# A change to a kernel

A Trainium2 kernel in raw Bass. Each change is traced through the code before it is run; then its result is given, and at the end why.

## The inputs

From the reference program:

~~~python
D_MODEL = 1024
BATCH = 1
SEQ = 256
DEPTH = 1
MEM_LEN = 256
HEAD_DIM = 64
LRU_WIDTH = D_MODEL // 2
LRU_BLOCKS = 8
LRU_BLOCK_W = LRU_WIDTH // LRU_BLOCKS
CONV_W = 4
LRU_C = 8.0
MOBA_HEADS = 4
MOBA_WIDTH = MOBA_HEADS * HEAD_DIM
MOBA_BLOCK = 256
MOBA_TOPK = 3
Q_CHUNK = 128
MEM_HEADS = 4
MEM_WIDTH = MEM_HEADS * HEAD_DIM
MIX_WIDTH = LRU_WIDTH + MOBA_WIDTH + MEM_WIDTH
IN_WIDTH = 2 * LRU_WIDTH + 3 * MOBA_WIDTH + MEM_WIDTH
D_FF = ((8 * D_MODEL // 3 + 127) // 128) * 128
NORM_EPS = 1e-6
DEPTH_2 = 2
CONV_DIM = 512
CONV_WIDTH = 3
NSA_HEADS = 8
NSA_GROUPS = 2
HEADS_PER_GROUP = NSA_HEADS // NSA_GROUPS
ROT_DIM = HEAD_DIM // 4
ROPE_THETA = 500000.0
CMP_BLOCK = 32
CMP_STRIDE = 16
CMP_HIDDEN = 256
SLC_BLOCK = 64
N_SELECT = 16
WINDOW = 512
MEM_HEAD_DIM = 128
D_FF_2 = 2816
Q_BLOCK = 128
EPS = 1e-6
NEG = -1e30
BIG = 1e30
MIX_IN = 3 * CONV_DIM + NSA_HEADS * HEAD_DIM + 6 * NSA_GROUPS * HEAD_DIM + 3 * NSA_HEADS + MEM_HEADS * MEM_HEAD_DIM + 3 * D_MODEL
def setup_inputs(seed=0):
    out = dict(first_inputs(seed))
    for name, value in second_inputs(seed + 1).items():
        if name != "x":
            out[name + "_2"] = value
    return out
def setup_inputs(seed=0):
    import zlib
    import numpy as np
    out = dict(_drawn_inputs(seed))
    spreads = {}
    factors = {'ffn1_norm': 3.093,
     'mix_norm': 3.153,
     'mem_norm': 8.0,
     'lru_a_b': 55.08,
     'lru_x_b': 46.236,
     'moba_q_norm': 8.0,
     'moba_k_norm': 8.0,
     'mem_q_norm': 8.0,
     'mem_k_norm': 8.0,
     'ffn2_norm': 10.843,
     'mem_norm_2': 39.869,
     'cmp_pos_k_2': 64.0,
     'cmp_k_b1_2': 200.0,
     'cmp_v_b1_2': 200.0,
     'lru_conv_b': 4.967,
     'ffn1_norm_pre_2': 38.467,
     'ffn1_norm_post_2': 55.275,
     'mix_norm_post_2': 30.786,
     'cmp_pos_v_2': 8.0,
     'cmp_k_w1_2': 8.0,
     'cmp_k_w2_2': 8.0,
     'cmp_v_w1_2': 8.0,
     'cmp_v_w2_2': 8.0,
     'w_branch_nsa_2': 6.361,
     'ffn2_norm_pre_2': 44.349,
     'ffn2_norm_post_2': 64.0,
     'conv_w_2': 4.635,
     'w_branch_conv_2': 4.719}
    for name, (base, spread) in spreads.items():
        noise = np.random.default_rng([zlib.crc32(name.encode()), seed]).standard_normal(out[name].shape)
        drawn = base * np.exp(spread * noise) if base else spread * noise
        out[name] = __import__('jax').numpy.asarray(drawn.astype(out[name].dtype))
    for name, factor in factors.items():
        out[name] = (out[name] * factor).astype(out[name].dtype)
    return out
~~~

## The kernel

This version passes the check below. Parts that the changes do not touch are left out, as marked.

~~~python
from contextlib import ExitStack
import numpy as np
import concourse.bass as bass
from concourse import mybir
F32 = mybir.dt.float32
F32R = mybir.dt.float32r
I32 = mybir.dt.int32
ALU = mybir.AluOpType
ACT = mybir.ActivationFunctionType
AX_X = mybir.AxisListType.X
P = 128
T = 256
TT = T // P
D = 1024
KD = D // P
D_FF = 2816
LAYERS = 2
# ... lines 18 to 22 left out
HD = 64
# ... lines 24 to 30 left out
CMP_HIDDEN = 256
CMP_PAIRS = CMP_BLOCK // 2
GROUPS = 2
# ... lines 34 to 39 left out
UNIT = 2048
RING = 3
CHUNK = 256
CHUNKS = D_FF // CHUNK
FFN_UNITS = 3 * CHUNKS
# ... lines 45 to 48 left out
B1_UNITS = B1_FFN2 + FFN_UNITS
L_FFN1 = 0
L_MEM = L_FFN1 + FFN_UNITS
L_CONV = L_MEM + 4
L_KV, L_Q, L_KVS, L_QMEM, L_STEPS = L_CONV + 6, L_CONV + 7, L_CONV + 9, L_CONV + 11, L_CONV + 13
L_MERGE = [L_STEPS + k for k in (0, 3, 6, 7)] + [L_STEPS + k for k in range(8, 16)]
L_CMP = (L_STEPS + 1, L_STEPS + 4)
L_EXACT = [n + half for n in L_CMP for half in range(2)]
L_BR = L_STEPS + 16
L_OUT = L_BR + 6
# ... lines 59 to 64 stand in the diff
F_MERGE = [21, 24, 29, 32] + list(range(34, 42))
F_CMP, F_HID, F_ROT, F_KCVC, F_FILLS = (22, 27), (26, 31), (23, 25, 28, 30), 33, 42
assert F1_FILLS % 3 == 0 and F_FILLS % 3 == 0
S1_GATE, S1_SMALL = 0, 8
S1_HEADS = {"q": 4, "k": 5, "mem_k": 6, "mem_q": 7}
S_GATE, S_GATE_T, S_PLAIN, S_ROT, S_HID, S_KCVC, S_SMALL = 0, 1, 2, (4, 5, 7, 8), (6, 9), 10, 11
# ... lines 71 to 76 stand in the diff
CONV_STEP = 3
CONV_FREE = 8
def merge_parts(p):
# ... lines 80 to 82 left out
    first = 4 + 2 * t
# ... lines 84 to 87 left out
    at = 0
# ... lines 89 to 100 left out
class Section:
    def __init__(self, layer=None):
        self.layer = layer
    def at(self, first, per_layer, k):
        return k if self.layer is None else self.layer * per_layer + (first + k)
    def unit(self, n):
# ... lines 107 to 114 stand in the diff
        return self.at(F1_FILLS, F_FILLS, f)
def wait(eng, sem, value):
    if not isinstance(value, int) or value > 0:
        eng.wait_ge(sem, value)
class Steps:
    def __init__(self, eng, sem, first, per_layer):
        self.eng, self.sem, self.totals = eng, sem, (first, per_layer)
    def enter(self, sec):
        self.sec, self.n = sec, 0
# ... lines 124 to 134 left out
class Job:
    def __init__(self, q, k, v, bias, scale, keys, causal, m, row, tile, first, last, factor=None):
        self.q, self.k, self.v, self.bias, self.scale = q, k, v, bias, scale
        self.keys, self.causal, self.m, self.row = keys, causal, m, row
        self.tile, self.first, self.last, self.factor = tile, first, last, factor
# ... lines 140 to 150 left out
    def pt_width(self):
        return T * self.key_tiles - sum(self.span(kt) for kt in range(self.key_tiles))
def build(nc, stream, b1_params, l_params, post_in, x_in, xT_in, mem1_in, mem1T_in, mem2_in, mem2T_in, pos_in, const_in, alibi_in, out):
    with ExitStack() as ctx:
        plan = {"at": -(-nc.sbuf_base // 64) * 64}
        def room(size):
            start = plan["at"]
            plan["at"] += -(-size // 32) * 32
            assert plan["at"] <= nc.sbuf_usable_end, plan["at"]
            return start
        def place(name, shape, start, dtype=F32):
            return nc.alloc_sbuf_tensor_at(name, shape, dtype, offset=start).ap()
        def new(name, shape, dtype=F32):
            return place(name, shape, room(4 * int(np.prod(shape[1:]))), dtype)
        raw = new("raw", [P, RING, UNIT])
# ... lines 166 to 172 stand in the diff
        heads1 = place("heads1", [P, TT, 16, HD], r_scaled)
        rot = place("rot", [P, TT, 16, HD], r_scaled)
        params = new("params", [P, max(B1P_N, LP_N)])
        plan["at"] = X_AT
        xT_hi = new("xT_hi", [P, KD, T], F32R)
        xT_lo = new("xT_lo", [P, KD, T], F32R)
        post = new("post", [P, D])
        r_memk = room(4096)
        memkT = place("memkT", [P, 4, T], r_memk)
        lru_y = place("lru_y", [P, LRU_TILES, T], r_memk)
        memv = new("memv", [P, TT, 512])
        r_big = room(24576)
# ... lines 185 to 237 left out
        hid = [new(f"hid{c}", [P, 2, GROUPS * N_CMP]) for c in range(2)]
        kcT = new("kcT", [P, GROUPS * N_CMP])
        vc = new("vc", [P, GROUPS, HD])
        gates = new("gates", [P, TT, GATES])
        pos_i = new("pos_i", [P, TT], I32)
        angle = new("angle", [P, 6, TT * ROT])
        trig = new("trig", [P, 2, TT, ROT])
        sums = new("sums", [P, 32])
        var = new("var", [P, 32])
        rstd = new("rstd", [P, 32])
        ysums = new("ysums", [P, 2 * TT])
        neg_half = new("neg_half", [P, 32])
        minus_one = new("minus_one", [P, LRU_TILES])
        norm_eps = new("norm_eps", [P, TT])
        half_rstd = new("half_rstd", [P, TT])
        norm_row = new("norm_row", [P, T])
# ... lines 254 to 260 stand in the diff
            return const[:, at:at + n]
        def b1p(name):
            at, n = B1P[name]
# ... lines 264 to 271 left out
            return ctx.enter_context(nc.psum_tensor(name, [P, 4, 512], F32))
        acc = psum("acc")
        work = psum("work")
# ... lines 275 to 280 stand in the diff
        sq_ready, pow_asked, pow_ready = sem("sq_ready"), sem("pow_asked"), sem("pow_ready")
        xs_ready, xT_ready = sem("xs_ready"), sem("xT_ready")
        xhi_ready, xlo_ready = sem("xhi_ready"), sem("xlo_ready")
# ... lines 284 to 298 left out
        values_done, tile_hi, tile_lo = sem("values_done"), sem("tile_hi"), sem("tile_lo")
# ... lines 300 to 388 left out
        def sums_ready(eng, sec, r, n, i, c):
            if i == 0:
                eng.wait_ge(sum0_ready, sec.at(3, 3, r + 1))
            elif c == 1:
                eng.wait_ge(unit_used, sec.unit(n + 1))
            elif r == 1:
                eng.wait_ge(unit_used, sec.unit(n))
            else:
                eng.wait_ge(sum1_ready, sec.at(2, 2, r // 2 + 1))
        def exact(sec, n):
            return sec.layer is not None and n in L_EXACT
# ... lines 400 to 413 left out
        def first_part(tile, h):
            return tile[:, UNIT // 2 * h:UNIT // 2 * (h + 1)]
        def turned_bank(r, k=0):
            return acc[:, r, :] if k == 2 else (work[:, 2, :], work[:, 3, :], acc[:, 0, :], acc[:, 1, :])[r]
        def x_gain(sec, k):
            return (b1p if sec.layer is None else lp)("g_x")[:, KD * (k - k // 2):KD * (k - k // 2) + KD]
# ... lines 420 to 424 left out
        def _(sp):
            def load(n, trip=0):
# ... lines 427 to 435 stand in the diff
                sp.dma_start(first_part(raw[:, 0, :], h), first_part(stream[0], h)).then_inc((first_landed, landed[0])[h], 16)
            load(1)
            for i in range(TT):
                sp.dma_start(x[:, i, :], x_in[P * i:P * i + P, :]).then_inc(x_loaded[i], 16)
            load(2)
            sp.dma_start(params[:, KD * 3:B1P_N], b1_params[:, KD * 3:B1P_N]).then_inc(params_loaded, 16)
# ... lines 442 to 454 stand in the diff
                    sp.wait_ge(x_ready, 12 * (1 + LAYERS) - 3 + 2 * i + c)
                    sp.dma_start(out[P * i:P * i + P, cols(c)], x[:, i, cols(c)]).then_inc(stored, 16)
            sp.wait_ge(stored, 64)
        @block.gpsimd
        def _(pool):
# ... lines 460 to 496 left out
            for layer in range(LAYERS):
                for k, place in enumerate([both] + mem_norm + [post_norm[0], x_norm[0], post_norm[1], x_norm[1]] + post_norm + [both] + post_norm):
                    root(Section(layer), k, place)
        @block.scalar
# ... lines 501 to 510 stand in the diff
                    act.wait_ge(unit_used, sec.unit(n - RING + 1))
                    act.wait_ge(landed[s], sec.landed(n))
                nc.scalar.activation(hi[:, s, begin:end], raw[:, s, begin:end], ACT.Copy).then_inc(hi_ready if end == UNIT else hi_piece, 1)
            def load_post(sec, r):
                act.dma_start(post, post_in[bass.ds(sec.layer * 3 + r, 1)].to_broadcast([P, D])).then_inc(post_loaded, 16)
            def x_squares(sec, r, i):
                for c in range(2):
                    if sec.layer is None and r == -1:
# ... lines 519 to 547 left out
            def first_split_high(h):
                act.wait_ge((first_landed, landed[0])[h], 16)
# ... lines 550 to 553 left out
                if h == 1:
                    ins.then_inc(hi_ready, 1)
            def mem_row_out(sec):
                act.wait_ge(spread_turned, mem_row_at(sec))
                nc.scalar.activation(mem_row, work[:, 3, 0:T], ACT.Copy, scale=ROOT_D).then_inc(row_ready, 1)
            def row_out(sec, k):
                act.wait_ge(spread_turned, row_at(sec, k))
                nc.scalar.activation(norm_row, work[:, 2, 0:T], ACT.Copy, scale=ROOT_D).then_inc(row_ready, 1)
# ... lines 562 to 566 left out
            def ffn(sec, u0, k, begin=None, mem_gain=None, more=True, middle=None):
# ... lines 568 to 571 left out
                def high_h(j, n, trip=0):
                    act.wait_ge(h_ready, c0 + j + 1)
                    if n is not None:
                        act.wait_ge(unit_used, sec.unit(n + 1) + trip * RING)
                    nc.scalar.activation(hT_hi.rearrange("p f t -> p (f t)"), h_sb, ACT.Copy).then_inc(hThi_ready, 1)
                def tile_silu_out(i):
# ... lines 578 to 580 left out
                    else:
                        act.wait_ge(unit_used, sec.unit(u0 + 2))
# ... lines 583 to 591 left out
                else:
# ... lines 593 to 598 left out
                    nc.scalar.activation(hT_hi.rearrange("p f t -> p (f t)"), work[:, 3, :], ACT.Copy).then_inc(hThi_ready, 1)
# ... lines 600 to 627 left out
                nc.scalar.activation(hT_last[0].rearrange("p f t -> p (f t)"), h_sb, ACT.Copy).then_inc(hThi_ready, 1)
# ... lines 629 to 638 left out
            def by_unit(sec, f, n, trip=0):
                act.wait_ge(unit_used, sec.unit(n + 1) + trip * RING)
# ... lines 641 to 649 left out
            def copy_out(bank, dst, func=ACT.Copy):
                nc.scalar.activation(dst, bank, func).then_inc(evac_done, 1)
# ... lines 652 to 659 left out
            def copy_pT(sec, n, job):
                act.wait_ge(pT_ready, sec.at(*JOBS, n + 1))
                if probs(sec, n) is probT:
                    wait(act, values_done, sec.at(*PAIRS, n // 2))
                r, w = job.rows(0), job.pt_width()
                nc.scalar.activation(probs(sec, n)[0:r, n % 2, 0:w], score_bank(n)[0:r, 0:w], ACT.Copy).then_inc(pT_copied, 1)
            def high_tile(sec, n, job):
                if job.tile_done:
                    act.wait_ge(values_done, sec.at(*PAIRS, n // 2 + 1))
                    nc.scalar.activation(tile_dst(sec, job.tile)[0], tile_bank(sec, job.tile), ACT.Copy).then_inc(tile_hi, 1)
# ... lines 670 to 706 left out
            for w in range(2):
                bank = by_unit(sec, F1_LRU_X + w, B1_LRU_X + w)
                nc.scalar.activation(lru_in[:, 2 * w:2 * w + 2, CONV_W - 1:], bank.rearrange("p (c t) -> p c t", c=2),
                                     ACT.Copy).then_inc(evac_done, 1)
# ... lines 711 to 715 left out
            for w in range(4):
                bank = by_small(sec, F1_GATE + w, S1_GATE + w)
                dst, bias = (lru_r, b1p("a_b")) if w < 2 else (lru_i, b1p("x_b"))
# ... lines 719 to 722 left out
            def head_out(name):
                kind = HEADS[name]
# ... lines 725 to 740 left out
            for i in range(TT):
                bank = by_rows(sec, F1_VC, B1_VC + 1, i, 2)
                nc.scalar.activation(v_sb[:, i, :, :].rearrange("p s n -> p (s n)"), bank[:, 0:T], ACT.Copy)
                nc.scalar.activation(heads1[:, i, 8:12, :].rearrange("p h d -> p (h d)"), bank[:, T:2 * T],
                                     ACT.Copy).then_inc(evac_done, 1)
# ... lines 746 to 768 left out
            for c in range(0, LRU_TILES, 2):
                act.wait_ge(lruy_ready, c // 2 + 1)
                nc.scalar.activation(mix_hi[:, c:c + 2, :], lru_y[:, c:c + 2, :], ACT.Copy).then_inc(lruhi_ready, 1)
# ... lines 772 to 785 left out
            for layer in range(LAYERS):
# ... lines 787 to 813 left out
                for c in range(2):
                    for g in range(GROUPS):
                        part = bank[HD * g:HD * g + HD, T * c:T * c + T]
# ... lines 817 to 831 left out
                for i in range(TT):
                    bank = by_rows(sec, F_KVS, L_KVS + 1, i, 2).rearrange("p (s kv g d) -> p s kv g d", s=2, kv=2, g=GROUPS)
                    dst = rot[:, i, 8:16, :].rearrange("p (s g u) d -> p s g u d", s=2, g=GROUPS)
                    for u in range(2):
                        nc.scalar.activation(dst[:, :, :, u, :], bank[:, :, 0, :, :], ACT.Copy)
                    nc.scalar.activation(v_sb[:, i, :, :].rearrange("p s (g d) -> p s g d", g=GROUPS),
                                         bank[:, :, 1, :, :], ACT.Copy).then_inc(evac_done, 1)
# ... lines 839 to 847 left out
                def step_work(kind, k):
                    if kind == "merge":
                        split_high(sec, L_MERGE[k] + 2)
                        if k < 2:
                            split_high(sec, L_CMP[k] + 2)
                        merge_out(k)
                    elif kind == "cmp":
                        split_high(sec, L_CMP[k] + 3)
                        copy_out(by_unit(sec, F_CMP[k], L_CMP[k] + 1)[:, 0:CMP_HIDDEN], cmp_rows[k])
                    elif kind == "hid":
                        bank = by_small(sec, F_HID[k], S_HID[k])
                        for t in range(2):
                            ins = nc.scalar.activation(hid[k][:, t, :], bank[:, GROUPS * N_CMP * t:GROUPS * N_CMP * (t + 1)],
                                                       ACT.Gelu_apprx_tanh, bias=lp(("k_b1", "v_b1")[k])[:, t:t + 1])
                        ins.then_inc(evac_done, 1)
                    elif kind == "rot":
                        copy_out(by_small(sec, F_ROT[k], S_ROT[k]), pair(headT, k))
                    else:
                        bank = by_small(sec, F_KCVC, S_KCVC)
                        nc.scalar.activation(kcT, bank[:, 0:GROUPS * N_CMP], ACT.Copy)
                        copy_out(bank[0:N_CMP, T:T + GROUPS * HD], vc[0:N_CMP, :, :].rearrange("p g d -> p (g d)"))
                def sigmoid(b):
                    g = merge[:, KD * T * b:KD * T * (b + 1)]
                    nc.scalar.activation(g, g, ACT.Sigmoid).then_inc(gate_ready, 1)
# ... lines 872 to 880 stand in the diff
                        if end == 2 * KD:
                            if w == CONV_FREE:
                                act.wait_ge(convlo_ready, layer + 1)
                            merge_out(w)
                    if p == CONV_STEP:
                        nc.scalar.activation(br_hi[0], conv_y, ACT.Copy).then_inc(convhi_ready, 1)
# ... lines 887 to 902 left out
                for c in range(4):
                    act.wait_ge(merged_ready, layer * 4 + c + 1)
                    nc.scalar.activation(pair(merged_hi, c), pair(merged, c), ACT.Copy).then_inc(mhi_ready, 1)
# ... lines 906 to 916 left out
                ffn(sec, L_FFN2, 1, more=layer + 1 < LAYERS)
                post_sums(sec, 2, L_UNITS - 1, 0)
                if layer + 1 < LAYERS:
                    act.wait_ge(params_loaded, 16 * (3 + layer))
                    tile_x_high(Section(layer + 1), 0, 0)
                post_sums(sec, 2, L_UNITS - 1, 1)
                if layer + 1 < LAYERS:
                    split_high(sec, L_UNITS + 1)
        @block.vector
        def _(dve):
# ... lines 927 to 938 stand in the diff
                    dve.wait_ge(hi_ready, sec.unit(n + 1))
                else:
                    dve.wait_ge(hi_piece, sec.at(*PIECES, count))
                ins = nc.vector.tensor_tensor(lo[:, s, begin:end], raw[:, s, begin:end], hi[:, s, begin:end].bitcast(F32), ALU.subtract)
                if end == UNIT:
                    ins.then_inc(lo_ready, 1)
# ... lines 945 to 973 left out
            def first_split_low(h):
                dve.wait_ge((first_hi, hi_ready)[h], 2 - h)
                nc.vector.tensor_tensor(first_part(lo[:, 0, :], h), first_part(raw[:, 0, :], h), first_part(hi[:, 0, :], h).bitcast(F32),
                                        ALU.subtract).then_inc((first_lo, lo_ready)[h], 1)
# ... lines 978 to 1010 left out
            def ffn(sec, u0, k, begin=None, mem_gain=None, more=True, middle=None):
                c0 = sec.at(2 * CHUNKS, 2 * CHUNKS, k * CHUNKS)
                def scaled_a(j, n, trip=0):
                    dve.wait_ge(unit_used, sec.unit(n + 1) + trip * RING)
                    wait(dve, h_ready, c0 + j)
                    nc.vector.tensor_tensor(silu_a.rearrange("p (c t) -> p c t", c=2), work[:, 0, :].rearrange("p (c t) -> p c t", c=2),
                                            norm_row.unsqueeze(1).to_broadcast([P, 2, T]), ALU.mult).then_inc(first_read, 1)
                def gated(j, n, trip=0):
                    dve.wait_ge(silu_ready, c0 + j + 1)
                    dve.wait_ge(unit_used, sec.unit(n + 1) + trip * RING)
                    wait(dve, hTlo_ready, c0 + j)
                    nc.vector.tensor_tensor(h_sb, silu_a, work[:, 1, :], ALU.mult).then_inc(h_ready, 1)
                def low_h(j, high, low):
                    dve.wait_ge(hThi_ready, c0 + j + 1)
                    nc.vector.tensor_tensor(low.rearrange("p f t -> p (f t)"), h_sb,
                                            high.rearrange("p f t -> p (f t)").bitcast(F32), ALU.subtract).then_inc(hTlo_ready, 1)
# ... lines 1027 to 1038 left out
                else:
# ... lines 1040 to 1045 left out
                    nc.vector.tensor_tensor(hT_lo.rearrange("p f t -> p (f t)"), work[:, 3, :],
                                            hT_hi.rearrange("p f t -> p (f t)").bitcast(F32), ALU.subtract).then_inc(hTlo_ready, 1)
# ... lines 1048 to 1123 left out
            def low_tile(sec, job):
                if job.tile_done:
                    dve.wait_ge(tile_hi, sec.at(*TILES, job.tile + 1))
                    high, low = tile_dst(sec, job.tile)
                    nc.vector.tensor_tensor(low, tile_bank(sec, job.tile), high.bitcast(F32), ALU.subtract).then_inc(tile_lo, 1)
# ... lines 1129 to 1154 left out
            def head_roots(first, n, scratch=squares):
                for i in range(TT):
                    part, square = heads1[:, i, first:first + n, :], scratch[:, i, 0:n, :]
# ... lines 1158 to 1164 left out
            def head_scaled(p, first, n):
                root_ready(sec, p)
                for i in range(TT):
                    part = heads1[:, i, first:first + n, :]
# ... lines 1169 to 1172 left out
            for half in range(2):
                split_low(sec, B1_LRU_X + half + 3)
                dve.wait_ge(evac_done, F1_LRU_X + half + 1)
# ... lines 1176 to 1251 left out
            for c in range(0, LRU_TILES, 2):
                dve.wait_ge(lruhi_ready, c // 2 + 1)
                nc.vector.tensor_tensor(mix_lo[:, c:c + 2, :], lru_y[:, c:c + 2, :], mix_hi[:, c:c + 2, :].bitcast(F32),
                                        ALU.subtract).then_inc(lrulo_ready, 1)
# ... lines 1256 to 1284 left out
            for layer in range(LAYERS):
# ... lines 1286 to 1321 left out
                for c, name in enumerate(("pos_k", "pos_v")):
                    nc.vector.memset(cmp_x[c][:, :, GROUPS * N_CMP:COLS], 0.0)
                    for g in range(GROUPS):
                        base = cmp_src[c][:, g, :]
# ... lines 1326 to 1349 left out
                def step_work(kind, k):
                    if kind == "merge":
                        split_low(sec, L_MERGE[k] + 2)
                    elif kind == "cmp":
                        split_low(sec, L_CMP[k] + 3)
                def merge_low(p):
                    for w, begin, end in merge_parts(p):
                        low_piece(sec, L_MERGE[w] + 2, P * begin, P * end, w - 4 + 1)
                jobs = jobs_of(sec)
                step_work("merge", 0)
                for p in range(len(jobs) // 2):
                    if p < 2:
# ... lines 1362 to 1373 stand in the diff
                        dve.wait_ge(convhi_ready, layer + 1)
                        nc.vector.tensor_tensor(br_lo[0], conv_y, br_hi[0].bitcast(F32), ALU.subtract).then_inc(convlo_ready, 1)
# ... lines 1376 to 1379 left out
                def merged_low(c):
                    dve.wait_ge(mhi_ready, layer * 4 + c + 1)
                    c2 = slice(2 * c, 2 * c + 2)
                    nc.vector.tensor_tensor(merged_lo[:, c2, :], merged[:, c2, :], merged_hi[:, c2, :].bitcast(F32),
                                            ALU.subtract).then_inc(mlo_ready, 1)
                for w in range(6):
                    split_low(sec, L_BR + w + 2)
                    b, half = w // 2, w % 2
# ... lines 1388 to 1394 left out
                    for k in range(2):
                        if k == 0:
                            dve.wait_ge(br_half, layer * 6 + w + 1)
                        else:
                            dve.wait_ge(unit_used, sec.unit(L_BR + w + 1))
# ... lines 1400 to 1432 left out
        def _(pe):
# ... lines 1434 to 1437 left out
            def parts_ready(sec, n, trip=0):
                pe.wait_ge(lo_ready, sec.unit(n + 1) + trip * RING)
            def rows_half(sec, n, half, i, dst, a_hi, a_lo, first=0, ready=None):
                s = sec.slot(n)
                for q in range(4):
# ... lines 1443 to 1445 left out
                    last = product(dst, a_hi[:, kt, P * i:P * i + P], a_lo[:, kt, P * i:P * i + P],
                                   hi[:, s, 512 * q:512 * q + 512], lo[:, s, 512 * q:512 * q + 512],
                                   half == first and q == 0, half != first and q == 3)
                return last
            def bank_free(sec, f, trip=0):
                wait(pe, evac_done, sec.fill(f - 2) + trip * 3)
            def rows_unit(sec, n, f, half, a=(xT_hi, xT_lo)):
                parts_ready(sec, n + half)
                for i in range(TT):
                    if half == 0:
                        bank_free(sec, f + i)
                    last = rows_half(sec, n + half, half, i, work[:, (f + i) % 3, :], *a)
                    if half == 1 and i == 0:
                        last.then_inc(row_first, 1)
                last.then_inc(unit_used, 1)
            def rows(sec, n, f, a=(xT_hi, xT_lo)):
# ... lines 1462 to 1468 stand in the diff
                    last = product(bank[:, T * c:T * c + T], hi[:, s, w], lo[:, s, w], a[0][:, kt, :], a[1][:, kt, :],
                                   kt == 0, kt == KD - 1)
                return last
# ... lines 1472 to 1476 left out
            def first_chunk(sec, n):
                def part_products(part, turn, kts):
                    s = sec.slot(n + part)
                    w, a = ((hi, xT_hi), (hi, xT_lo), (lo, xT_hi))[turn]
# ... lines 1481 to 1493 left out
                for h in range(2):
                    pe.wait_ge(xhi_ready, 2 * h + 2)
                    for c in range(2):
                        if h == 0:
                            pe.wait_ge(first_hi, c + 1)
                        elif c == 0:
                            pe.wait_ge(hi_ready, 1)
# ... lines 1501 to 1503 left out
                        first_products(h, 1, c)
                    pe.wait_ge((first_lo, lo_ready)[h], 1)
                    for c in range(2):
                        last = first_products(h, 2, c)
                last.then_inc(unit_used, 1)
                pe.wait_ge(hi_ready, sec.unit(n + 2))
                part_products(1, 0, range(KD))
                part_products(1, 1, range(KD))
                norm_turned(sec, 0)
                parts_ready(sec, n + 1)
                part_products(1, 2, range(KD)).then_inc(unit_used, 1)
            def token_chunk(sec, n, k):
                e = entry(sec, k)
                def tile_products(i, half, turn, ready=None):
                    s = sec.slot(n + half)
                    a, w = ((xT_hi, hi), (xT_lo, hi), (xT_hi, lo))[turn]
                    for q in range(4):
                        if ready is not None and q % 2 == 0:
                            pe.wait_ge(ready, tile_step(sec, k, i, 2 * half + q // 2))
                        last = nc.tensor.matmul(work[:, i, :], a[:, 4 * half + q, P * i:P * i + P], w[:, s, 512 * q:512 * q + 512],
                                                start=(half, turn, q) == (0, 0, 0), stop=(half, turn, q) == (1, 2, 3))
                    return last
                pe.wait_ge(hi_ready, sec.unit(n + 1))
                tile_products(0, 0, 0, tile_high)
                tile_products(0, 0, 1, tile_low)
                parts_ready(sec, n)
                tile_products(0, 0, 2)
                tile_turns(sec, 3 * k, 1, (0, 1))
                pe.wait_ge(hi_ready, sec.unit(n + 2))
                tile_products(0, 1, 0, tile_high)
                tile_turns(sec, 3 * k, 1, (2, 3))
                tile_products(0, 1, 1)
                parts_ready(sec, n + 1)
                tile_products(0, 1, 2).then_inc(tile_in, 1)
                for half in range(2):
                    tile_products(1, half, 0, tile_high)
                    tile_products(1, half, 1, tile_low)
                    tile_products(1, half, 2).then_inc(unit_used, 1)
# ... lines 1542 to 1550 left out
            def channels(sec, n, f, trip=0, a=(xT_hi, xT_lo), begin=0, end=2 * KD):
# ... lines 1552 to 1555 left out
                if end == 2 * KD:
                    last.then_inc(unit_used, 1)
# ... lines 1558 to 1589 left out
            def ffn(sec, u0, k, mem=False, following=None):
                c0 = sec.at(2 * CHUNKS, 2 * CHUNKS, k * CHUNKS)
                def chunk_in(n, j, trip):
                    for part in range(2):
                        pe.wait_ge((first_read, h_ready)[part], c0 + j)
                        parts_ready(sec, n + part, trip)
                        channel_steps(sec, work[:, part, :], n + part, (xT_hi, xT_lo)).then_inc(unit_used, 1)
                def out_tile(n, i, h, first=False, final=False, between=None):
                    s = sec.slot(n)
                    for c in range(2):
                        for f in range(2):
# ... lines 1601 to 1603 left out
                            last = product(acc[:, 2 * i + c, :], h[0][:, f, P * i:P * i + P], h[1][:, f, P * i:P * i + P],
                                           hi[:, s, w], lo[:, s, w], first and f == 0, final and f == 1)
# ... lines 1606 to 1608 left out
                def chunk_out(n, j, trip, first=False):
                    pe.wait_ge(hTlo_ready, c0 + j + 1)
                    parts_ready(sec, n, trip)
                    for i in range(TT):
                        last = out_tile(n, i, (hT_hi, hT_lo), first)
                    last.then_inc(unit_used, 1)
                def second_chunk_in(n, between=None):
                    for part in range(2):
                        if between and part == 1:
                            between()
                        pe.wait_ge((first_read, h_ready)[part], c0 + 1)
                        s = sec.slot(n + part)
                        pe.wait_ge(hi_ready, sec.unit(n + part + 1))
                        for turn in range(3):
                            if turn == 2:
                                parts_ready(sec, n + part)
                            w, a = ((hi, xT_hi), (hi, xT_lo), (lo, xT_hi))[turn]
                            for c in range(2):
                                for kt in range(KD):
                                    at = P * (KD * c + kt)
                                    last = nc.tensor.matmul(work[:, part, T * c:T * c + T], w[:, s, at:at + P], a[:, kt, :],
                                                            start=(turn, c, kt) == (0, 0, 0), stop=(turn, c, kt) == (2, 1, KD - 1))
                        last.then_inc(unit_used, 1)
                if sec.layer is None and k == 0:
# ... lines 1633 to 1656 left out
                out_tile(before, 1, (hT_hi, hT_lo)).then_inc(unit_used, 1)
                out_tile(last_unit, 1, hT_last, final=True, between=following).then_inc(unit_used, 1)
            def output(sec, n, a, ready, following, first=0):
# ... lines 1660 to 1662 left out
                for c in range(2):
# ... lines 1664 to 1666 left out
                    last.then_inc(unit_used, 1)
                parts_ready(sec, n + 2)
                for i in range(TT):
                    for c in range(2):
# ... lines 1671 to 1676 left out
                        elif i == 1:
                            last.then_inc(unit_used, 1)
# ... lines 1679 to 1703 left out
            def values(sec, p, jobs):
# ... lines 1705 to 1707 left out
                if jobs[a].first and jobs[a].tile >= banks:
                    pe.wait_ge(tile_lo, sec.at(*TILES, jobs[a].tile + 1 - banks))
# ... lines 1710 to 1737 left out
            def head_turn(name):
                kind = HEADS[name]
# ... lines 1740 to 1752 left out
            vc_half(1).then_inc(unit_used, 1)
# ... lines 1754 to 1756 left out
            for p in range(len(jobs) // 2):
                g, q = divmod(p, 2)
                channels(sec, B1_LRU_G + g, F1_LRU_G[g], begin=8 * q, end=8 * q + 8)
# ... lines 1760 to 1767 left out
                    if p + 1 == 2:
                        pe.wait_ge(evac_done, F1_MEMQ + 1)
                    scores(sec, p + 1, jobs)
# ... lines 1771 to 1776 stand in the diff
                elif kt < LRU_TILES and kt % 2 == 0:
                    pe.wait_ge(lrulo_ready, kt // 2 + 1)
            output(sec, B1_OUT, (mix_hi, mix_lo), mixed_ready, lambda: tile_turns(sec, 3, 0, range(4)), first=1)
            ffn(sec, B1_FFN2, 1, following=lambda: tile_turns(Section(0), 0, 0, range(4)))
            for layer in range(LAYERS):
# ... lines 1782 to 1788 left out
                with pe.Fori(0, 2) as trip:
# ... lines 1790 to 1816 left out
                channels(sec, L_QMEM + 1, F_QMEM[1])
                def compressed(c):
                    pe.wait_ge(cmpx_ready, layer * 2 + c + 1)
# ... lines 1820 to 1830 stand in the diff
                    n = GROUPS * N_CMP
                    for t in range(2):
                        last = nc.tensor.matmul(work[:, F_HID[c] % 3, n * t:n * t + n], cmp_rows[c][:, P * t:P * t + P], cst("stack")[:, 0:n],
# ... lines 1834 to 1848 left out
                def step_work(kind, k):
                    if kind == "merge":
                        channels(sec, L_MERGE[k], F_MERGE[k])
                    elif kind == "cmp":
                        compressed(k)
                    elif kind == "hid":
                        hidden(k)
                    elif kind == "rot":
                        pe.wait_ge(rot_ready, layer + 1)
                        if k % 2:
                            bank_free(sec, F_HID[k // 2])
                        transposes(sec, F_ROT[k], lambda c, i: rot[:, i, 4 * k + 2 * c:4 * k + 2 * c + 2, :].rearrange("p h d -> p (h d)"))
                    else:
                        compressed_out()
# ... lines 1863 to 1880 left out
                def branch(w):
# ... lines 1882 to 1894 left out
                    last.then_inc(unit_used, 1)
# ... lines 1896 to 1902 left out
                pe.wait_ge(tile_lo, sec.at(*TILES, TILES[1]))
# ... lines 1904 to 1917 left out
def turn_parts():
    rest, parts = TURN, []
    for bits in (5, 14, 23):
        part = np.floor(rest * 2.0 ** bits) / 2.0 ** bits
# ... lines 1922 to 1948 left out
def output_units(w, first=0):
# ... lines 1950 to 1960 left out
        at, n = table[name]
# ... lines 1962 to 1968 left out
        at = 64 * (n % 2)
# ... lines 1970 to 1975 left out
        at, n = CONST[name]
# ... lines 1977 to 2050 left out
~~~

## The check

Each version is built for the chip and then run in the instruction-level simulator with its race detector on. The run must end, and the outputs must be finite and agree with the reference within bounds. A version can fail by a data race, a semaphore race, a deadlock, NaN or inf, wrong values, a read of memory that it has not written, or a refusal by the build. The simulator fills memory that was never written with NaN and refuses most reads of bytes that still belong to an earlier tile.

## Change 1, to the kernel above

~~~diff
--- before.py
+++ after.py
@@ -59,6 +59,9 @@
 L_FFN2 = L_OUT + 4
 L_UNITS = L_FFN2 + FFN_UNITS
 UNITS = B1_UNITS + LAYERS * L_UNITS
+L_MOVED = L_STEPS + 3
+L_FREED_BY = {L_MOVED: L_STEPS - 2, L_STEPS + 6: L_STEPS, L_STEPS + 7: L_MOVED}
+DIRECT = [B1_UNITS + layer * L_UNITS + L_CMP[1] + half for layer in range(LAYERS) for half in range(2)]
 F1_MEM, F1_LRU_X, F1_QK, F1_GATE, F1_VC, F1_MEMQ, F1_FILLS = 0, 2, 4, 6, 10, 12, 15
 F1_LRU_G = (13, 14)
 F_MEMK, F_MEMV, F_CONV, F_KV, F_GATE, F_Q, F_GATE_T, F_KVS, F_QMEM, F_PLAIN = 0, 2, 4, 10, 11, 12, 14, 15, (17, 20), 18
@@ -71,6 +74,7 @@
 STEP_WORK = {0: (("cmp", 0), ("rot", 0), ("merge", 1), ("rot", 1), ("hid", 0)),
              1: (("cmp", 1), ("rot", 2), ("merge", 2), ("rot", 3), ("hid", 1), ("merge", 3)),
              2: (("kcvc", 0),)}
+EVACUATED_AHEAD = 2
 HEADS = {"q": 0, "k": 1, "mem_q": 2, "mem_k": 3}
 EARLY_HEADS = ("q", "k", "mem_k")
 FIRST_NSA = 2
@@ -107,8 +111,13 @@
         return self.at(B1_UNITS, L_UNITS, n)
     def slot(self, n):
         return self.unit(n) % RING
+    def home(self, n):
+        return self.slot(n - 2) if self.layer is not None and n == L_MOVED else self.slot(n)
+    def freed_by(self, n):
+        return L_FREED_BY.get(n, n - RING) if self.layer is not None else n - RING
     def landed(self, n):
-        return 16 * (self.unit(n) // RING + 1)
+        direct = sum(u <= self.unit(n) and u % RING == self.slot(n) for u in DIRECT)
+        return 16 * (self.unit(n) // RING + 1 - direct)
     def small(self, f):
         return self.at(S1_SMALL, S_SMALL, f)
     def fill(self, f):
@@ -166,7 +175,9 @@
         r_hi = room(4 * RING * UNIT)
         hi = place("hi", [P, RING, UNIT], r_hi, F32R)
         whole = place("whole", [P, RING, UNIT], r_hi)
-        lo = new("lo", [P, RING, UNIT], F32R)
+        r_lo = room(4 * RING * UNIT)
+        lo = place("lo", [P, RING, UNIT], r_lo, F32R)
+        whole_lo = place("whole_lo", [P, RING, UNIT], r_lo)
         x = new("x", [P, TT, D])
         r_scaled = room(8192)
         xs = place("xs", [P, TT, D], r_scaled)
@@ -254,7 +265,7 @@
         row_scale = new("row_scale", [P, TT])
         mem_row = new("mem_row", [P, T])
         soft = new("soft", [P, 2, 3, TT])
-        passed = new("passed", [P, LAYERS * len(L_EXACT)])
+        passed = new("passed", [P, 2 * LAYERS * len(L_EXACT)])
         lam_t = new("lam_t", [P, 7, LRU_TILES])
         def cst(name):
             at, n = CONST[name]
@@ -275,6 +286,7 @@
         def sem(name):
             return ctx.enter_context(nc.semaphore(name))
         landed = [sem(f"landed{s}") for s in range(RING)]
+        direct_landed = [sem(f"direct_landed{half}") for half in range(2)]
         hi_ready, lo_ready, unit_used = sem("hi_ready"), sem("lo_ready"), sem("unit_used")
         ident_loaded, x_loaded, mem_loaded = sem("ident_loaded"), [sem(f"x_loaded{i}") for i in range(TT)], sem("mem_loaded")
         tables_loaded, half_set = sem("tables_loaded"), sem("half_set")
@@ -427,9 +439,18 @@
                 wait(sp, lo_ready, n - RING + 1 + trip * RING)
                 sp.dma_start(raw[:, n % RING, :], stream[n + trip * RING]).then_inc(landed[n % RING], 16)
             def load_turns(first, end):
-                with sp.Fori(0, (end - first) // RING) as trip:
+                turns = (end - first) // RING
+                with sp.Fori(0, turns) as trip:
                     for n in range(first, first + RING):
                         load(n, trip)
+                return first + RING * turns
+            def load_used(n, used):
+                sp.wait_ge(unit_used, used + 1)
+                sp.dma_start(raw[:, n % RING, :], stream[n]).then_inc(landed[n % RING], 16)
+            def load_direct(base, half):
+                n = base + L_CMP[1] + half
+                sp.wait_ge(unit_used, base + L_STEPS - 1 + 1)
+                sp.dma_start((whole, whole_lo)[half][:, (base + L_STEPS + 2) % RING, :], stream[n]).then_inc(direct_landed[half], 16)
             for h in range(2):
                 kts = slice(4 * h, 4 * h + 4)
                 sp.dma_start(xT_raw[:, kts, :].rearrange("p k t -> p (k t)"), xT_in[:, 4 * T * h:4 * T * h + 4 * T]).then_inc(xT_loaded[h], 16)
@@ -442,13 +463,20 @@
             at = RING
             for layer in range(LAYERS):
                 base = B1_UNITS + layer * L_UNITS
-                turns = (base + 1 - at) // RING
-                load_turns(at, at + RING * turns)
-                at += RING * turns
+                at = load_turns(at, base + 1)
                 sp.dma_start(params[:, 0:LP_N], l_params[layer]).then_inc(params_loaded, 16)
-            turns = (UNITS - at) // RING
-            load_turns(at, at + RING * turns)
-            for n in range(at + RING * turns, UNITS):
+                first = base + L_CMP[1]
+                at = load_turns(at, first)
+                for n in range(at, first):
+                    load(n)
+                load_direct(base, 0)
+                load_direct(base, 1)
+                load(first + 2)
+                load_used(first + 3, base + L_CMP[0])
+                load_used(first + 4, base + L_CMP[0] + 1)
+                at = first + 5
+            at = load_turns(at, UNITS)
+            for n in range(at, UNITS):
                 load(n)
             for i in range(TT):
                 for c in range(2):
@@ -501,10 +529,11 @@
         def _(act):
             def split_high(sec, n, trip=0):
                 s = sec.slot(n)
-                wait(act, unit_used, sec.unit(n - RING + 1) + trip * RING)
+                if exact(sec, n):
+                    return
+                wait(act, unit_used, sec.unit(sec.freed_by(n) + 1) + trip * RING)
                 act.wait_ge(landed[s], sec.landed(n) + trip * 16)
-                dst = (whole if exact(sec, n) else hi)[:, s, :]
-                nc.scalar.activation(dst, raw[:, s, :], ACT.Copy).then_inc(hi_ready, 1)
+                nc.scalar.activation(hi[:, sec.home(n), :], raw[:, s, :], ACT.Copy).then_inc(hi_ready, 1)
             def high_piece(sec, n, begin, end):
                 s = sec.slot(n)
                 if begin == 0:
@@ -872,9 +901,12 @@
                 jobs = jobs_of(sec)
                 step_work("merge", 0)
                 for p in range(len(jobs) // 2):
+                    ahead = EVACUATED_AHEAD if p == 1 else 0
+                    for kind, k in STEP_WORK.get(p, ())[:ahead]:
+                        step_work(kind, k)
                     for n in pair_of(p):
                         exps(sec, n, jobs[n])
-                    for kind, k in STEP_WORK.get(p, ()):
+                    for kind, k in STEP_WORK.get(p, ())[ahead:]:
                         step_work(kind, k)
                     for w, begin, end in merge_parts(p):
                         high_piece(sec, L_MERGE[w] + 2, P * begin, P * end)
@@ -927,12 +959,14 @@
             step = Steps(dve, dve_step, DVE_STEPS[0], DVE_STEPS[1])
             def split_low(sec, n, trip=0):
                 s = sec.slot(n)
+                if exact(sec, n):
+                    k = 2 * (len(L_EXACT) * sec.layer + L_EXACT.index(n))
+                    nc.vector.memset(passed[:, k:k + 1], 0.0).then_inc(hi_ready, 1)
+                    nc.vector.memset(passed[:, k + 1:k + 2], 0.0).then_inc(lo_ready, 1)
+                    return
                 dve.wait_ge(hi_ready, sec.unit(n + 1) + trip * RING)
-                if exact(sec, n):
-                    k = len(L_EXACT) * sec.layer + L_EXACT.index(n)
-                    nc.vector.memset(passed[:, k:k + 1], 0.0).then_inc(lo_ready, 1)
-                    return
-                nc.vector.tensor_tensor(lo[:, s, :], raw[:, s, :], hi[:, s, :].bitcast(F32), ALU.subtract).then_inc(lo_ready, 1)
+                to = sec.home(n)
+                nc.vector.tensor_tensor(lo[:, to, :], raw[:, s, :], hi[:, to, :].bitcast(F32), ALU.subtract).then_inc(lo_ready, 1)
             def low_piece(sec, n, begin, end, count):
                 s = sec.slot(n)
                 if end == UNIT:
@@ -1362,12 +1396,15 @@
                         split_low(sec, L_CMP[p] + 2)
                     for n in pair_of(p):
                         score(sec, n, jobs[n])
+                    ahead = EVACUATED_AHEAD if p == 1 else 0
+                    for kind, k in STEP_WORK.get(p, ())[:ahead]:
+                        step_work(kind, k)
                     for n in pair_of(p):
                         normalise(sec, n, jobs[n])
                     if p > 1:
                         for n in pair_of(p - 2):
                             low_tile(sec, jobs[n])
-                    for kind, k in STEP_WORK.get(p, ()):
+                    for kind, k in STEP_WORK.get(p, ())[ahead:]:
                         step_work(kind, k)
                     merge_low(p)
                     if p == CONV_STEP + 1:
@@ -1462,7 +1499,7 @@
                 for half in range(2):
                     rows_unit(sec, n, f, half, a)
             def channel_steps(sec, bank, n, a, begin=0, end=2 * KD):
-                s = sec.slot(n)
+                s = sec.home(n)
                 for at in range(begin, end):
                     c, kt = divmod(at, KD)
                     w = slice(P * at, P * at + P)
@@ -1771,6 +1808,8 @@
             values(sec, p, jobs)
             def mixed_ready(kt):
                 if kt == LRU_TILES:
+                    pe.wait_ge(tile_lo, jobs[-1].tile - 1)
+                elif kt == KD - 2:
                     pe.wait_ge(tile_lo, jobs[-1].tile)
                 elif kt == KD - 1:
                     pe.wait_ge(tile_lo, jobs[-1].tile + 1)
@@ -1820,11 +1859,16 @@
                     bank_free(sec, F_CMP[c])
                     for half in range(2):
                         n, pairs = L_CMP[c] + half, CMP_PAIRS // 2
-                        parts_ready(sec, n)
+                        if c == 0:
+                            pe.wait_ge(landed[sec.slot(n)], sec.landed(n))
+                            unit = raw[:, sec.slot(n), :]
+                        else:
+                            pe.wait_ge(direct_landed[half], 16 * (layer + 1))
+                            unit = (whole, whole_lo)[half][:, sec.slot(L_STEPS + 2), :]
                         for q in range(pairs):
                             m, g = pairs * half + q, q % STACK
                             last = nc.tensor.matmul(work[COLS * g:COLS * g + COLS, F_CMP[c] % 3, 0:CMP_HIDDEN], cmp_x[c][:, m, :],
-                                                    whole[:, sec.slot(n), CMP_HIDDEN * q:CMP_HIDDEN * (q + 1)],
+                                                    unit[:, CMP_HIDDEN * q:CMP_HIDDEN * (q + 1)],
                                                     start=m < STACK, stop=m >= CMP_PAIRS - STACK)
                         last.then_inc(unit_used, 1)
                 def hidden(c):
~~~

### Trace

1. Hunks in order.
   - New constants: `L_MOVED`, `L_FREED_BY`, `DIRECT`.
   - `EVACUATED_AHEAD = 2`.
   - `home`, `freed_by` and a corrected `landed` count.
   - `whole_lo`, a plain view over the bytes of `lo`.
   - `passed` doubled.
   - Semaphores `direct_landed[0..1]`.
   - SP: `load_used`, `load_direct` and a new load sequence.
   - ACT: `split_high` skips exact units and writes slot `home`.
   - ACT and DVE: two steps of p == 1 move forward.
   - DVE: `split_low` increments `hi_ready` for exact units.
   - PE: `channel_steps` reads `home`, `mixed_ready` waits in three stages, `compressed` reads `raw` or the direct buffers.

2. Numbers. FFN_UNITS = 33, so L_MEM = 33, L_CONV = 37, L_QMEM = 48, L_STEPS = 50, L_MERGE = 50, 53, 56, 57, 58..65, L_CMP = (51, 54), L_EXACT = 51, 52, 54, 55, L_BR = 66, L_UNITS = 109. L_MOVED = 53 and L_FREED_BY = {53: 48, 56: 50, 57: 53}. Relative slots: 48, 51, 54, 57 are A; 49, 52, 55, 58 are B; 50, 53, 56, 59 are C. `home(53)` is slot(51) = A. Both direct loads go to slot(52) = B, `whole` for 54 and `whole_lo` for 55.

3. Does a direct DMA overwrite live data in hi/lo slot B? Its last tenant is unit 49, because 52 is no longer copied into `whole`. `load_direct` waits `unit_used >= base + 50`, which is unit 49 finished on PE. That PE work waited for the DVE low part, itself behind the ACT copy, so those accesses precede too. SP's `(base + L_STEPS + 2) % RING` and PE's `sec.slot(L_STEPS + 2)` agree. The next writer of B is unit 58, freed by 55, so `unit_used >= 56` covers both PE reads.

4. hi/lo slot A: 48, then 53, then 57. `split_high(53)` waits `unit_used >= 49`; 57 waits `unit_used >= 54`, unit 53 done. Slot C: 50, then 56, which waits `unit_used >= 51`. DVE writes `lo` at the same `home` after `hi_ready`. PE's merge 1 runs through `channel_steps`, which now uses `home`; other users of `slot` print with other units. Each tenancy is separated by a wait.

5. Raw slots. A: 51 is read directly by PE, so `load_used(first + 3, base + 51)`, unit 57, waits `unit_used >= base + 52`. B: 58 waits for 53, meaning 52 is used. C: `load(56)` waits `lo_ready >= 54`, so raw 53 has been split. Then load(59) waits 57, protecting raw 56, and load(60) waits 58, protecting raw 57. Memset counts for 51 and 52 no longer protect raw, but the two `load_used` waits do.

6. `landed`. For 57 on slot A one direct unit (54) is subtracted, for 58 on B one (55), for 59 on C none. In layer 1 `DIRECT` counts by absolute slot, so both layers are handled. Each landed semaphore has only one load outstanding: the next load in a slot waits for a consumer that waited on the former. `direct_landed` reaches 16 per layer, and PE waits `16 * (layer + 1)`; layer 1's load waits for layer 1's unit 49, after PE's layer 0 waits. The Trainium skill's DMA page says that only the full 16 means all data landed, and these waits ask for full multiples.

7. `hi_ready` now has increments from ACT and DVE; can a wait be met by the wrong one? DVE's 51 comes after its own wait of 51 for unit 50. For unit 53 it waits 54, after its own increments for 51 and 52; the only other contribution is ACT's 53. ACT's 56 cannot come early: its raw needs load(56), behind `lo_ready >= 54`, which DVE gives after that wait. For 56 the wait is 57, after DVE's 54 and 55. ACT's 57 may be early, but ACT executes in order, so 56 is counted before it. No other printed wait asks for 52, 53, 55 or 56. `lo_ready` is DVE's alone, in unit order 52, 53, 54, 55, 56, 57.

8. `passed` has 2 * 2 * 4 = 16 columns; the largest index is 2 * (4 + 3) + 1 = 15. SBUF grows 32 bytes; the total cannot be formed from the printed lines. `raw`, `whole` and `whole_lo` are F32, as the earlier `whole` operand was, and 256 * q ends at 2048 for q = 7.

9. SP turns. After layer 0 `at = base + 59`; to base + 110 that is 51 units, 17 turns. Layer 1 goes 53 units to its unit 54: 17 turns and 2 single loads. The tail is 50 units: 16 turns and 2. No unit is skipped, since 54 and 55 are direct, 56 to 58 explicit. The layer 1 `params` load now follows the load of unit base' exactly, at or after its former place, so it is not earlier against readers. ACT's wait for params precedes `split_high(L_UNITS + 1)`, and load(base') needs only unit 106 split, so no circle there.

10. Does SP's order stall the splits? load(53) needs 50 split. The direct loads need 49 used, which needs nothing later. load(56) needs 53 split: ACT does that in merge step 0, with `unit_used >= 49`. 57 needs 51 used, reading raw already landed. DVE's early `split_low(57)` waits for ACT's 57, which ACT also does ahead of its exps. It needs 53 used, a step of p = 0. The chain moves forward.

11. Evacuating ahead. At p == 1 ACT does ("cmp", 1) and ("rot", 2) before `exps`. The first waits for unit 55, the second for the transposes of fill 28. Fills stay in order: 22 to 26 in p = 0, then 27, 28. PE's `compressed(1)` needs bank_free(27), so fill 25, evacuated in p = 0, and rot 2 needs at most fill 26, `hid` of p = 0. A cycle arises only if PE needs pair 1's probabilities before those steps; PE's loop, lines 1863 to 1880, is left out. ACT's second part of the steps still follows `exps`, and the moved pair is the first in PE's list. The earlier write of `headT` is still behind PE's own transposes for it. Aliases of `cmp_rows` are in left-out lines.

12. `mixed_ready`. Four pairs of jobs run (`g, q = divmod(p, 2)`) and the mem heads begin at pair 2, per `if p + 1 == 2: pe.wait_ge(evac_done, F1_MEMQ + 1)`. With one tile per pair, the last tile is 3. At kt 4 the wait is 2, covering tiles 0 and 1 for kt 4 and 5; kt 6 waits 3 and kt 7 waits 4. With attention width starting at tile LRU_TILES, each read is covered, even if `first=1` takes this half first.

13. Weighing. No printed access lacks a wait. The riskiest new access is the direct DMA into slot B of `hi` and `lo`, closed by `sp.wait_ge(unit_used, base + L_STEPS - 1 + 1)` before it and by unit 58's wait for unit 55 after. Remaining doubts are the unseen PE order around p == 1, which would give a deadlock, and the two-engine `hi_ready`. The forecast is a pass.

Verdict before the run: it passes the check (chance of passing: 82 in 100).

### Result

The version failed with a semaphore race.

~~~text
SemaphoreRace: Activation (I-1266) increments semaphore 105:hi_ready from 137 to 138 and is not ordered after DVE (I-3263)'s wait for it >= 137, which can be met by DVE (I-3258) (incremented it to 135), DVE (I-3260) (incremented it to 136) and also by DVE (I-3258) (incremented it to 135) and this update: on hardware the wait may pass after either.
~~~

## Trying a fix

DVE (I-3263) is `split_low` of layer unit 56, waiting for `hi_ready` 137; I-3258 and I-3260 are DVE's memsets for units 54 and 55, making 135 and 136; Activation (I-1266) is the copy of unit 57, making 138. Step 7 dismissed this. DVE's wait can pass before its own I-3260 has counted, so 134 plus I-3258 plus ACT's 56 and 57 also gives 137. The moved increments of `hi_ready`, with `EVACUATED_AHEAD` taking unit 57 in front of `exps`, leave ACT's 57 ordered after neither I-3260 nor the wait. The repair tried here orders it. A `lo_ready` wait for unit 56's low part puts it after I-3263 and keeps the early evacuation. Unit 56 itself is held by load(56), behind 53's low part; 58 follows 57.

~~~diff
--- before.py
+++ after.py
@@ -533,4 +533,6 @@
                     return
                 wait(act, unit_used, sec.unit(sec.freed_by(n) + 1) + trip * RING)
+                if sec.layer is not None and n == L_CMP[1] + 3:
+                    act.wait_ge(lo_ready, sec.unit(n))
                 act.wait_ge(landed[s], sec.landed(n) + trip * 16)
                 nc.scalar.activation(hi[:, sec.home(n), :], raw[:, s, :], ACT.Copy).then_inc(hi_ready, 1)
~~~

`lo_ready` at `sec.unit(57)` comes from the subtraction that follows DVE's wait for unit 56, so ACT's increment for 57 is ordered after that wait in both layers. DVE gives it before the scores of pair 1, needing only ACT's unit 56 and pair 0's work, all earlier on ACT, so no circle appears. No space is added. The left-out PE order and aliases around pair 1 remain the doubt; a pass is likely. Chance of passing: 84 in 100.

The patched version passed the check.

The pass confirms that a wait on unit 56's low part removes the ambiguity; the patched version was not run on a chip. It adds more order than the rule needs: `lo_ready` at `sec.unit(n - 1)`, given by unit 55's memset, would already follow both DVE increments; that weaker wait was not run. ACT's copy of unit 57 gives up its overlap with DVE's subtraction for 56. The order of pair 1's `exps` stays as changed.

## Why change 1 failed

The rule that decides: an increment that a `>=` wait did not count is safe when ordered after the wait or after every increment that the wait counted; here ACT's 57 is neither, and it can stand in for I-3260. Issue order on DVE does not put its own pending increment before its wait. In the first kernel ACT alone incremented `hi_ready`, in unit order, so no other set could reach a value.

Here the code suggests that only the checker objects: DVE supplies at most two of the three, and ACT's first is 56, in FIFO order, so the data read would be ready. Not run on a chip.

The trace in hindsight. Step 7 went wrong, and it stood at the right place. It said "For 56 the wait is 57, after DVE's 54 and 55" and "ACT's 57 may be early, but ACT executes in order, so 56 is counted before it". The first treats DVE's issue order as completion. The second shows that the data is ready, but not that one fixed set of increments meets the wait, which is what the semaphore-race check asks.

Listing contributors to `sec.unit(57)` would have shown two sets: 54, 55, 56 and 54, 56, 57.

Step 11 examined the early `("cmp", 1)` for deadlock and buffer reuse, with one harmless slip: for fill 27 `sec.fill(f - 2)` is the count that fill 24 reaches, so `bank_free` asks for fill 24, not fill 25. It did not ask which order against DVE is lost when `split_high(sec, L_CMP[k] + 3)` runs before `exps`; the patched version supplies that order with one wait. That `exps` carried this order, by waiting for scores that DVE issues after its wait for unit 56, is inferred: the bodies of `exps` and `score` are left out. Step 13 named the two-engine `hi_ready` as a doubt and still forecast a pass. The recounted figures of 51, 53 and 50 units in step 9 hold.

To carry over. When a change gives a counting semaphore a second incrementing engine, list for each wait every set of increments that can reach its value, counting the waiting engine's own earlier increments as possibly pending; data that is ready anyway does not clear the check.
